# A change to a kernel

A Trainium2 kernel in raw Bass. Each change is traced through the code before it is run; then its result is given, and at the end why.

## The inputs

From the reference program:

~~~python
D_MODEL = 1024
BATCH = 1
SEQ = 512
DEPTH = 1
DEC_BATCH = 8
DEC_SEQ = 1
PAST_LEN = 2048
PAGE_SIZE = 128
HEAD_DIM = 64
GROUP_WIDTH = D_MODEL // 4
A_HEADS = GROUP_WIDTH // HEAD_DIM
NSA_HEADS = GROUP_WIDTH // HEAD_DIM
DSA_HEADS = GROUP_WIDTH // HEAD_DIM
CONV_CH = GROUP_WIDTH
RWKV_W_RANK = 32
RWKV_A_RANK = 32
RWKV_G_RANK = 64
RWKV_DECAY_SCALE = 0.606531
RWKV_GN_EPS = 64e-5
NSA_CMP_BLOCK = 32
NSA_CMP_HIDDEN = 128
NSA_SEL_BLOCK = 64
NSA_TOPN = 16
NSA_LOCAL_BLOCKS = 2
NSA_WINDOW = 512
DSA_TOPK = 256
IDX_HEADS = 4
IDX_DIM = 32
CONV_K = 3
N_EXPERTS = 32
TOP_K = 4
EXPERT_FF = D_MODEL
SWIGLU_LIMIT = 7.0
SWIGLU_ALPHA = 1.702
MOE_MAX_BLOCK = 256
Q_BLOCK = 128
DN_ALPHA = (2 * DEPTH) ** 0.25
DN_BETA = (8 * DEPTH) ** -0.25
NEG_INF = -1e30
FORCE_SCORE = 1e4
A_COLS = 3 * GROUP_WIDTH + RWKV_W_RANK + RWKV_A_RANK + RWKV_G_RANK
B_COLS = GROUP_WIDTH + 6 * HEAD_DIM + 3 * NSA_HEADS
D_COLS = 3 * CONV_CH
IN_COLS = A_COLS + B_COLS + C_COLS + D_COLS
~~~

The reference program's inputs, by name, type and shape:

~~~text
x_prompt: float32 [1, 512, 1024]
x_sample: float32 [8, 1, 1024]
state_rwkv: float32 [1, 8, 4, 64, 64]
state_rwkv_shift: float32 [1, 8, 896]
cache_nsa_cmp: float32 [1, 160, 128, 2, 64]
cache_nsa_slc: float32 [1, 160, 128, 2, 64]
state_nsa_win: float32 [1, 8, 512, 2, 64]
cache_dsa_kv: float32 [1, 160, 128, 2, 64]
cache_dsa_idx: float32 [1, 160, 128, 32]
state_conv: float32 [1, 8, 2, 256]
page_table: int32 [8, 16]
c_prompt: float32 [1, 1024]
c_sample: float32 [8, 1024]
w_ada: float32 [1, 1024, 6144]
b_ada: float32 [1, 6144]
w_in: float32 [1, 1024, 2864]
w_out: float32 [1, 1024, 1024]
ln1_g: float32 [1, 1024]
ln1_b: float32 [1, 1024]
ln2_g: float32 [1, 1024]
ln2_b: float32 [1, 1024]
rwkv_mu: float32 [1, 896]
rwkv_w0: float32 [1, 256]
rwkv_w2: float32 [1, 32, 256]
rwkv_a0: float32 [1, 256]
rwkv_a2: float32 [1, 32, 256]
rwkv_g2: float32 [1, 64, 256]
rwkv_kk: float32 [1, 4, 64]
rwkv_ka: float32 [1, 4, 64]
rwkv_rk: float32 [1, 4, 64]
rwkv_gn_g: float32 [1, 256]
rwkv_gn_b: float32 [1, 256]
nsa_pe: float32 [1, 32, 2, 64]
nsa_w1: float32 [1, 2, 2048, 128]
nsa_w2: float32 [1, 2, 128, 64]
conv_w: float32 [1, 3, 256]
moe_wr: float32 [1, 1024, 32]
moe_br: float32 [1, 32]
moe_wgu: float32 [1, 32, 1024, 2048]
moe_bgu: float32 [1, 32, 2048]
moe_wd: float32 [1, 32, 1024, 1024]
moe_bd: float32 [1, 32, 1024]
~~~

## The kernel

This version passes the check below. Parts that the changes do not touch are left out, as marked.

~~~python
from contextlib import ExitStack
import numpy as np
import concourse.bass as bass
from concourse import mybir
F32 = mybir.dt.float32
I32 = mybir.dt.int32
U32 = mybir.dt.uint32
ALU = mybir.AluOpType
ACT = mybir.ActivationFunctionType
AX = mybir.AxisListType
ds = bass.ds
D = 1024
KD = D // 128
SEQ, DEC = 512, 8
NTOK = SEQ + DEC
HALF = NTOK // 2
NT = SEQ // 128
PAST, PAGE = 2048, 128
HD, GW, HEADS = 64, 256, 4
E, TOPK, FF = 32, 4, 1024
# ... lines 21 to 27 left out
        self.sem, self.n = sem, 0
# ... lines 29 to 32 left out
PIECES = [
# ... lines 34 to 39 left out
def build(nc, io):
    top = ExitStack()
    with top:
        def sem(name):
            return top.enter_context(nc.semaphore(name))
        def sbt(ctx, name, shape, dt=F32):
            return ctx.enter_context(nc.sbuf_tensor(name, shape, dt, side="right"))
        def keep(ctx, name, shape, dt=F32):
            return ctx.enter_context(nc.sbuf_tensor(name, shape, dt, side="left"))
        G = {}
        ps = top.enter_context(nc.psum_tensor("ps", [128, 8, 512], F32))
# ... lines 51 to 53 left out
        G["vlink"] = Chain(sem("vlink"))
        G["alink"] = Chain(sem("alink"))
# ... lines 56 to 62 stand in the diff
            with ExitStack() as a:
                block_ada(nc, io, G, a, sem, sbt)
# ... lines 65 to 93 left out
            block_sample_attention(nc, io, G, c, sem, sbt)
        zctx.close()
# ... lines 96 to 106 stand in the diff
            block_experts(nc, io, G, c, sem, sbt)
        with ExitStack() as c:
            block_combine(nc, io, G, c, sem, sbt)
def block_ada(nc, io, G, ctx, sem, sbt):
    ps, ident, ones, xh, w_ring = G["ps"], G["ident"], G["ones"], G["xh"], G["w_ring"]
    vlink, alink, plink = G["vlink"], G["alink"], G["plink"]
    NP, W = 12, 512
# ... lines 114 to 120 left out
    x_in, c_in, b_in = sem("x_in"), sem("c_in"), sem("b_in")
# ... lines 122 to 126 left out
    with nc.Block() as block:
# ... lines 128 to 148 left out
        def _(pool):
            plink(pool, nc.gpsimd.memset(ident[:], 0.0))
            nc.gpsimd.affine_select(out=ident[:], in_=ident[:], compare_op=ALU.not_equal, fill=1.0, base=0,
                                    pattern=[[-1, 128]], channel_multiplier=1).then_inc(ident_ok, 1)
            nc.gpsimd.memset(ones[:], 1.0).then_inc(ident_ok, 1)
        @block.scalar
        def _(act):
            act.dma_start(mod[:], bass.AP(io["b_ada"].tensor, 0, [[0, 9], [1, 6 * D]])).then_inc(b_in, 16)
            act.wait_ge(c_in, 32)
            act.activation(crow[:], crow[:], ACT.Silu).then_inc(silu_ok, 1)
            act.wait_ge(var_ok, 1)
            act.activation(rstd[:], rstd[:], ACT.Sqrt).then_inc(rstd_ok, 1)
        @block.tensor
        def _(pe):
            pe.wait_ge(ident_ok, 2)
            pe.wait_ge(silu_ok, 1)
            for k in range(KD):
                mm = pe.transpose(ps[:, 0, k * 9:k * 9 + 9], crow[:, k * 128:(k + 1) * 128], ident[0:9, 0:9])
            mm.then_inc(cT_mm, 1)
            pe.wait_ge(cT_ok, 1)
            for j in range(NP):
                pe.wait_ge(ada_in[j % 3], 16 * (j // 3 + 1))
                if j >= 2:
                    pe.wait_ge(ada_ev, j - 1)
                for k in range(KD):
                    mm = pe.matmul(ps[0:9, 1 + j % 2, :], cT[:, k, :], ring[:, j % 3, k, :],
                                   start=(k == 0), stop=(k == KD - 1))
                mm.then_inc(ada_mm, 1)
        @block.vector
        def _(v):
# ... lines 179 to 190 left out
            def evacuate(j):
                v.wait_ge(ada_mm, j + 1)
                one = 1.0 if (j // 2) in (1, 4) else 0.0
                v.scalar_tensor_tensor(mod[:, j * W:(j + 1) * W], ps[0:9, 1 + j % 2, :], one,
                                       mod[:, j * W:(j + 1) * W], ALU.add, ALU.add).then_inc(ada_ev, 1)
# ... lines 196 to 205 left out
def block_proj(nc, io, G, ctx, sem, sbt):
    ps, ident, xh, w_ring, w_in = G["ps"], G["ident"], G["xh"], G["w_ring"], G["w_in"]
# ... lines 208 to 211 left out
    mod_in, h_ok, hT_mm, hT_ok = sem("mod_in"), sem("h_ok"), sem("hT_mm"), sem("hT_ok")
    z_mm, z_ev = sem("z_mm"), [sem("z_ev_v"), sem("z_ev_a")]
    chunks = [(n, i, c) for n, (_, _, cs) in enumerate(PIECES) for i, c in enumerate(cs)]
    last_chunk = {n: max(j for j, (m, _, _) in enumerate(chunks) if m == n) for n in range(len(PIECES))}
    def evac_parts(name):
        kind, i = name[0], name[1:]
# ... lines 218 to 223 left out
        if kind in "ND":
# ... lines 225 to 233 left out
        def _(sp):
            md = G["mod_dram"]
            sp.dma_start(mod_p[:], bass.AP(md.tensor, 0, [[0, 128], [D, 2], [1, D]])).then_inc(mod_in, 16)
            sp.dma_start(mod_s[:], md[1:9, 0:2 * D].rearrange("s (a d) -> s a d", a=2)).then_inc(mod_in, 16)
            for n in range(RING_IN, len(PIECES)):
                c0, w, _ = PIECES[n]
                sp.wait_ge(z_mm, last_chunk[n - RING_IN] + 1)
                sp.dma_start(w_ring[:, n % RING_IN, :, 0:w], io["w_in"][0, :, c0:c0 + w]
                             .rearrange("(k p) n -> p k n", p=128)).then_inc(w_in[n % RING_IN], 16)
# ... lines 243 to 304 left out
def block_rwkv(nc, io, G, ctx, sem, sbt):
    ps, ident, ones = G["ps"], G["ident"], G["ones"]
# ... lines 307 to 310 left out
    first, at = {}, 0
    for name, n in PRM:
        first[name], at = at, at + n
# ... lines 314 to 332 left out
    W, tmp, gg, kk, k2, bk, cum, kapW, nbW = (vec[:, i] for i in range(9))
# ... lines 334 to 378 left out
    with nc.Block() as block:
# ... lines 380 to 668 left out
        def _(v):
            L = lambda i: vlink(v, i)
            TT, TS, STT = v.tensor_tensor, v.tensor_scalar, v.scalar_tensor_tensor
# ... lines 672 to 881 left out
NBLK = DEC * NB_DEC
NX = NBLK + NB_P + 1
def block_compress(nc, io, G, ctx, sem, sbt):
    ps, ident = G["ps"], G["ident"]
# ... lines 886 to 891 left out
    idx = G["blk_idx"]
# ... lines 893 to 895 left out
    xT = sbt(ctx, "xT", [128, 2, 2, NBLK])
# ... lines 897 to 902 left out
    w_in_, pt_in, idx_ok, blk_in, cmp_st, row_out = (sem(n) for n in ("cw_in", "pt_in", "idx_ok", "blk_in", "cmp_st", "row_out"))
    r_mm, r_ev, t_mm, h_mm, g_ok, o_mm = (sem(n) for n in ("r_mm", "r_ev", "ct_mm", "ch_mm", "cg_ok", "co_mm"))
    tv_ev, ta_ev, x_ev = sem("ct_ev_v"), sem("ct_ev_a"), sem("cx_ev")
# ... lines 906 to 935 left out
        def _(pool):
            g = nc.gpsimd
            pool.wait_ge(idx_ok, 1)
            for t in range(4):
                g.indirect_dma_start(blk[:, t, :], None, io["cache_nsa_cmp"][0].rearrange("n (s j) a d -> (n s) (j a d)", s=4),
                                     bass.IndirectOffsetOnAxis(ap=idx[:, t:t + 1], axis=0)).then_inc(blk_in, 16)
# ... lines 942 to 1062 left out
SLC, WIN, DSA = 1, 2, 3
assert SEQ // 64 <= 16 and SEQ <= 512
def block_prompt_attention(nc, io, G, ctx, sem, sbt):
    ps, ident = G["ps"], G["ident"]
# ... lines 1067 to 1091 left out
    s_mm, s_ok, e_ok, p_ok, t_mm, t_ok, o_mm, o_ok = (sem("at_" + n) for n in (
# ... lines 1093 to 1096 left out
    N = len(units)
    ROUNDS = K_SEL // 8
    def nk(i):
        return (i + 1) * 128
# ... lines 1101 to 1120 stand in the diff
                L(g.tensor_scalar(ali[:, s], dist[:], -SLOPES[s], None, ALU.mult))
                L(g.affine_select(out=ali[:, s], in_=ali[:, s], compare_op=ALU.is_ge, fill=BIG, base=384,
                                  pattern=[[-1, 512]], channel_multiplier=1))
            L(g.iota(disti[:, 0:NT * NB_P].rearrange("p (t n) -> p t n", t=NT), pattern=[[128, NT], [-32, NB_P]],
                     base=-31, channel_multiplier=1))
# ... lines 1126 to 1131 left out
            for i in range(NT):
                pool.wait_ge(sc_ok, i + 1)
                L(g.affine_select(out=score[:, 0:nk(i)], in_=score[:, 0:nk(i)], compare_op=ALU.is_ge, fill=BIG,
                                  base=128 * i, pattern=[[-1, nk(i)]], channel_multiplier=1))
# ... lines 1136 to 1143 left out
        def _(pe):
# ... lines 1145 to 1175 left out
            def output(u):
                i, h, b = units[u]
                g, first, last = group(u)
# ... lines 1179 to 1230 left out
        def _(v):
            L = lambda i: vlink(v, i)
            gate = lambda i, h, j: gateR[:, i, 3 * h + j:3 * h + j + 1]
            def tile_start(i):
# ... lines 1235 to 1247 left out
                for h in range(HEADS):
                    n = 4 * i + h
                    v.wait_ge(i_rel, n + 1)
                    if h == 0:
                        if i >= 1:
                            v.wait_ge(selb_ok, i)
                        ins = v.tensor_scalar(score[:, 0:nk(i)], rel[:, n % 2, 0:nk(i)], wiR[:, i, h:h + 1], None, ALU.mult)
# ... lines 1255 to 1297 left out
            def evacuate(u):
                i, h, b = units[u]
                g, _, last = group(u)
                if not last:
                    return
                hb = 64 * (h % 2)
                v.wait_ge(o_mm, u + 1)
                c = (4 if b == DSA else 2) + h // 2
                v.tensor_copy(mixT[hb:hb + 64, c, i * 128:(i + 1) * 128], ps[hb:hb + 64, 4 + g % 2, 0:128])\
                    .then_inc(o_ok, 1)
# ... lines 1308 to 1326 left out
JP, JW = PAST // 64 + 2, SEQ // 64 + 2
# ... lines 1328 to 1331 left out
def block_sample_attention(nc, io, G, ctx, sem, sbt):
    ps, ident, ones, mixT = G["ps"], G["ident"], G["ones"], G["mixT"]
    vlink, alink, plink = G["vlink"], G["alink"], G["plink"]
    kcT, vcR, gateR, wiR, qN, qD, qI, idx = (G[n] for n in ("kcT", "vcR", "gateR", "wiR", "qN", "qD", "qI", "blk_idx"))
# ... lines 1336 to 1351 left out
    bias = scratch(1, 128, 2, JP, 8)
# ... lines 1353 to 1388 left out
    with nc.Block() as block:
# ... lines 1390 to 1567 left out
        def _(act):
            def exp(b, x):
                act.wait_ge(e_in, b + 1)
                nc.scalar.activation(x, x, ACT.Exp).then_inc(e_ok, 1)
            def evacuate(b):
                for g in range(first_chunk[b], first_chunk[b + 1]):
                    act.wait_ge(k_t, g + 1)
                    if g >= 2:
                        act.wait_ge(k_mm, g - 1)
                    nc.scalar.activation(KT[:, g % 2, :], ps[:, 4 + g % 2, :], ACT.Copy).then_inc(k_ev, 1)
            evacuate(0)
            exp(0, Pc)
            evacuate(1)
            exp(1, S[:].rearrange("p t j c -> p (t j c)"))
            evacuate(2)
            exp(2, S[:, :, 0:JW, :].rearrange("p t j c -> p t (j c)"))
            evacuate(3)
            exp(3, S[:].rearrange("p t j c -> p (t j c)"))
        @block.vector
        def _(v):
# ... lines 1588 to 1718 left out
            for b in range(4):
# ... lines 1720 to 1725 left out
                if b >= 2:
# ... lines 1727 to 1747 stand in the diff
    bgu = sbt(ctx, "bgu", [E, 2 * FF])
# ... lines 1749 to 1752 left out
    w_o_in = [sem("r_w_o0"), sem("r_w_o1")]
# ... lines 1754 to 1764 stand in the diff
    rev = sbt(ctx, "rev", [128, E])
    oh = sbt(ctx, "oh", [128, TOPK, NR, E])
    tmp = sbt(ctx, "tmp7", [128, NR, E])
    tops = sbt(ctx, "tops", [128, TOPK, NR])
    col = sbt(ctx, "col7", [128, NR])
# ... lines 1770 to 1783 stand in the diff
    with nc.Block() as block:
        @block.sync
        def _(sp):
# ... lines 1787 to 1789 left out
            sp.dma_start(xin[:, 0:NT, :], io["x_prompt"][0].rearrange("(t p) d -> p t d", p=128)).then_inc(x_in7, 16)
            sp.dma_start(xin[0:DEC, NT, :], io["x_sample"].rearrange("b s d -> (b s) d")).then_inc(x_in7, 16)
            md = G["mod_dram"]
            sp.dma_start(modP[:], bass.AP(md.tensor, 2 * D, [[0, 128], [D, 3], [1, D]])).then_inc(c_in7, 16)
            sp.dma_start(modS[:], md[1:9, 2 * D:5 * D].rearrange("s (a d) -> s a d", a=3)).then_inc(c_in7, 16)
            for i, n in enumerate(("ln1_g", "ln1_b")):
                sp.dma_start(ln1[:, i], bass.AP(io[n].tensor, 0, [[0, 128], [1, D]])).then_inc(c_in7, 16)
            sp.dma_start(wr[:], io["moe_wr"][0].rearrange("(k p) n -> p k n", p=128)).then_inc(w_in_, 16)
            sp.dma_start(br[:], bass.AP(io["moe_br"].tensor, 0, [[0, 128], [1, E]])).then_inc(w_in_, 16)
            sp.dma_start(bgu[:], io["moe_bgu"][0]).then_inc(w_in_, 16)
            for s, t in enumerate(order):
# ... lines 1801 to 1811 stand in the diff
                t = order[s]
# ... lines 1813 to 1822 left out
            def router(s):
                t = order[s]
                r = rows_of(t)
                pe.wait_ge(h_ok, s + 1)
                if s >= 1:
# ... lines 1828 to 1834 stand in the diff
                    m = pe.matmul(ps[0:r, 6, t * E:(t + 1) * E], h2T[:, s % 2, k, 0:r], wr[:, k, :],
                                  start=(k == 0), stop=(k == KD - 1))
# ... lines 1837 to 1847 left out
            pe.wait_ge(rv, 1)
# ... lines 1849 to 1852 left out
            for j in range(NR):
                m = pe.matmul(ps[:, 1, 0:E], ones[:], T1[:, j], start=(j == 0), stop=(j == NR - 1))
            for t in range(NR):
# ... lines 1856 to 1867 stand in the diff
                r = rows_of(t)
                for i in range(2):
                    act.wait_ge(var7, 2 * s + i + 1)
                    act.activation(rstd[0:r], mv[0:r, 1:2], ACT.Sqrt).then_inc(rs7, 1)
                act.wait_ge(t_mm, s + 1)
                act.activation(h2T[:, s % 2, :, 0:r], ps[:, 4:6, :].rearrange("p b (k t) -> p (b k) t", k=4)[:, :, 0:r],
                               ACT.Copy).then_inc(t_ev, 1)
            act.wait_ge(a_ok, 1)
            act.activation(tops[:], tops[:], ACT.Exp).then_inc(ra, 1)
# ... lines 1877 to 1894 left out
        def _(v):
# ... lines 1896 to 1906 left out
            v.wait_ge(x_in7, 32)
# ... lines 1908 to 1917 stand in the diff
                L(v.scalar_tensor_tensor(x, x, DN_ALPHA, hh, ALU.mult, ALU.add))
# ... lines 1919 to 1923 left out
                L(v.scalar_tensor_tensor(hh, x, mv[0:r, 0:1], m[0:r, 2], ALU.subtract, ALU.mult))
# ... lines 1925 to 1935 stand in the diff
            L(TT(logits[:, 0:NT], ps[:, 6, 0:NT * E].rearrange("p (t e) -> p t e", e=E),
                 bb.broadcast_to((128, NT, E)), ALU.add))
# ... lines 1938 to 1949 left out
            v.sem_inc(a_ok, 1)
# ... lines 1951 to 1960 left out
            for k in (1, 2, 3):
                L(TT(tmp[:], oh[:, k], e_(tops[:, k]), ALU.mult))
                L(TT(Gd[:], Gd[:], tmp[:], ALU.add))
            v.sem_inc(rv, 1)
# ... lines 1965 to 2205 stand in the diff
    x1 = sbt(ctx, "x1", [128, NR, D])
    rowsg = sbt(ctx, "rowsg", [128, NR, TOPK, D])
# ... lines 2208 to 2220 left out
    with nc.Block() as block:
        @block.sync
        def _(sp):
            sp.dma_start(bd[:], io["moe_bd"][0]).then_inc(b_in9, 16)
            sp.dma_start(x1[0:DEC, NT, :], G["x2_dram"][SEQ:NTOK]).then_inc(x_in9, 16)
            sp.dma_start(x1[:, 0:NT, :], G["x2_dram"][0:SEQ].rearrange("(t p) d -> p t d", p=128)).then_inc(x_in9, 16)
            md = G["mod_dram"]
            sp.dma_start(g2P[:], bass.AP(md.tensor, 5 * D, [[0, 128], [1, D]])).then_inc(c_in9, 16)
            sp.dma_start(g2S[:], md[1:9, 5 * D:6 * D]).then_inc(c_in9, 16)
            for i, n in enumerate(("ln2_g", "ln2_b")):
                sp.dma_start(ln2[:, i], bass.AP(io[n].tensor, 0, [[0, 128], [1, D]])).then_inc(c_in9, 16)
# ... lines 2232 to 2238 left out
        @block.gpsimd
        def _(pool):
# ... lines 2241 to 2247 stand in the diff
        def _(pe):
            pe.wait_ge(b_in9, 16)
            for s, t in enumerate(order):
                r = rows_of(t)
                if s >= 2:
                    pe.wait_ge(y_rd, s - 1)
                for a in range(2):
                    m = pe.matmul(ps[0:r, 2 * (s % 2) + a, :], GT[:, t * 128:t * 128 + r], bd[:, a * 512:(a + 1) * 512],
                                  start=True, stop=True)
                m.then_inc(y_mm, 1)
        @block.scalar
        def _(act):
            for s, t in enumerate(order):
                act.wait_ge(var9, s + 1)
                act.activation(rstd[0:rows_of(t)], mv[0:rows_of(t), 1:2], ACT.Sqrt).then_inc(rs9, 1)
# ... lines 2263 to 2300 left out
def kernel(**inputs):
# ... lines 2302 to 2304 left out
    arrays, io = {}, {}
# ... lines 2306 to 2308 left out
        io[name] = nc.dram_tensor(f"in_{name}", a.shape, mybir.dt.from_np(a.dtype), kind="ExternalInput").ap()
    for i, (shape, dtype) in enumerate(_OUTS):
        io[f"out{i}"] = nc.dram_tensor(f"out_{i}", shape, mybir.dt.from_np(np.dtype(dtype)),
                                       kind="ExternalOutput").ap()
# ... lines 2313 to 2315 left out
~~~

## The check

Each version is built for the chip and then run in the instruction-level simulator with its race detector on. The run must end, and the outputs must be finite and agree with the reference within bounds. A version can fail by a data race, a semaphore race, a deadlock, NaN or inf, wrong values, a read of memory that it has not written, or a refusal by the build. The simulator fills memory that was never written with NaN and refuses most reads of bytes that still belong to an earlier tile.

## Change 1, to the kernel above

~~~diff
--- before.py
+++ after.py
@@ -56,7 +56,7 @@
         G["plink"] = Chain(sem("plink"))
         G["mod_dram"] = nc.dram_tensor("mod_dram", (9, 6 * D), F32, kind="Internal").ap()
         G["x2_dram"] = nc.dram_tensor("x2_dram", (NTOK, D), F32, kind="Internal").ap()
-        G["outbuf"] = nc.dram_tensor("outbuf", ((MAX_CH + MAX_N) * SLOTS, D), F32, kind="Internal").ap()
+        G["outbuf"] = nc.dram_tensor("outbuf", (NROWS, D), F32, kind="Internal").ap()
         with ExitStack() as c:
             G["xh"] = sbt(c, "xh", [128, NT + 1, D])
             G["w_ring"] = sbt(c, "w_ring", [128, RING_IN, KD, 256])
@@ -96,11 +96,15 @@
         for name, shape, dt in (("slot_i", [128, NT + 1, TOPK], I32),
                                 ("gateW", [128, NT + 1, TOPK], F32),
                                 ("GT", [E, NTOK], F32),
-                                ("tab", [1, 2, E + 1], I32),
-                                ("rowtok", [SLOTS, MAX_CH + AHEAD], I32),
+                                ("tabF", [1, E + 1], I32),
+                                ("tabE", [1, MAX_CH + 1], I32),
+                                ("h2", [128, NR, D], F32),
+                                ("iot", [128, 128], F32),
+                                ("pos", [128, E, NR], F32),
+                                ("rows_left", [128, E], F32),
+                                ("row_id", [128, E], F32),
                                 ("biasT", [128, E, 16], F32)):
             G[name] = keep(top, name, shape, dt)
-        G["h2_dram"] = nc.dram_tensor("h2_dram", (NTOK, D), F32, kind="Internal").ap()
         with ExitStack() as c:
             block_out_router(nc, io, G, c, sem, sbt)
         with ExitStack() as c:
@@ -1101,20 +1105,11 @@
     def group(u):
         i, h, b = units[u]
         return (8 * i + h, b == SLC, b == WIN) if b != DSA else (8 * i + 4 + h, True, True)
-    zero = sbt(ctx, "zero", [SLOTS, D])
-    zero_ok, zero_st = sem("at_zero_ok"), sem("at_zero_st")
     with nc.Block() as block:
-        @block.sync
-        def _(sp):
-            sp.wait_ge(zero_ok, 1)
-            for g in range(E, MAX_CH + 1):
-                sp.dma_start(G["outbuf"][g * SLOTS:(g + 1) * SLOTS], zero[:]).then_inc(zero_st, 16)
-            sp.wait_ge(zero_st, 16 * (MAX_CH + 1 - E))
         @block.gpsimd
         def _(pool):
             g = nc.gpsimd
             L = lambda i: plink(pool, i)
-            g.memset(zero[:], 0.0).then_inc(zero_ok, 1)
             L(g.iota(disti[:], pattern=[[-1, 512]], base=384, channel_multiplier=1))
             L(g.tensor_copy(dist[:], disti[:]))
             for s in range(8):
@@ -1727,21 +1722,22 @@
                     for h in range(HEADS):
                         hb = 64 * (h % 2)
                         L(v.tensor_copy(mixT[hb:hb + 64, (2 if b == 2 else 4) + h // 2, SEQ:NTOK], acc[:, h:32:4]))
-SLOTS = 64
-MAX_CH = (NTOK * TOPK + E * SLOTS) // SLOTS
+SLOTS = 128
+NROWS = NTOK * TOPK
+MAX_CH = NROWS // SLOTS + E
 MAX_N = -(-NTOK // SLOTS)
-AHEAD = 1
 NR = NT + 1
+FAR = 1e6
 def block_out_router(nc, io, G, ctx, sem, sbt):
     ps, ident, ones, mixT = G["ps"], G["ident"], G["ones"], G["mixT"]
     vlink, alink, plink = G["vlink"], G["alink"], G["plink"]
-    slot_i, gateW, GT, tab, rowtok, biasT = (G[n] for n in ("slot_i", "gateW", "GT", "tab", "rowtok", "biasT"))
+    slot_i, gateW, GT, tabF, tabE, biasT = (G[n] for n in ("slot_i", "gateW", "GT", "tabF", "tabE", "biasT"))
+    h2, iot, pos, rows_left, row_id = (G[n] for n in ("h2", "iot", "pos", "rows_left", "row_id"))
     w_out = sbt(ctx, "w_out_s", [128, KD, D])
     xin = sbt(ctx, "xin", [128, NR, D])
     modP = sbt(ctx, "modP", [128, 3, D])
     modS = sbt(ctx, "modS", [DEC, 3, D])
     ln1 = sbt(ctx, "ln1", [128, 2, D])
-    h2 = sbt(ctx, "h2", [128, 2, D])
     h2T = sbt(ctx, "h2T", [128, 2, KD, 128])
     wr = sbt(ctx, "wr", [128, KD, E])
     br = sbt(ctx, "br", [128, E])
@@ -1754,11 +1750,9 @@
     w_in_, x_in7, c_in7, o_mm, o_rd, var7, rs7 = (sem("r_" + n) for n in ("w_in", "x_in", "c_in", "o_mm", "o_rd", "var", "rs"))
     h_ok, t_mm, t_ev, l_mm, x1_st, b_mm = (sem("r_" + n) for n in (
         "h_ok", "t_mm", "t_ev", "l_mm", "x1_st", "b_mm"))
-    h2_st = [sem("r_h2_st0"), sem("r_h2_st1")]
     x1_ok, g_cst, a_ok, rv, rp, ra = (sem("r_" + n) for n in ("x1_ok", "g_cst", "a_ok", "rv", "rp", "ra"))
     strict = sbt(ctx, "strict", [128, 128])
     ioti = sbt(ctx, "ioti", [128, 128], I32)
-    iot = sbt(ctx, "iot", [128, 128])
     toki = sbt(ctx, "toki", [128, NR], I32)
     tokf = sbt(ctx, "tokf", [128, NR])
     valid = sbt(ctx, "valid", [128, NR])
@@ -1770,14 +1764,14 @@
     T1 = sbt(ctx, "T1", [128, NR, E])
     Gd = sbt(ctx, "Gd", [128, NR, E])
     thr = sbt(ctx, "thr", [128, E, MAX_N])
-    edge = sbt(ctx, "edge", [128, MAX_CH + 1])
-    nch = sbt(ctx, "nch", [128, E + 2])
-    cum = sbt(ctx, "cum", [128, 2, E + 2])
+    nch = sbt(ctx, "nch", [128, E])
+    count = sbt(ctx, "count", [128, E])
+    one_e = sbt(ctx, "one_e", [128, E])
+    firstc = sbt(ctx, "firstc", [128, E + 1])
+    base = sbt(ctx, "base", [128, E + 1])
+    whose = sbt(ctx, "whose", [1, MAX_CH + 1, E - 1])
+    whosef = sbt(ctx, "whosef", [1, MAX_CH + 1])
     slotf = sbt(ctx, "slotf", [128, TOPK, NR])
-    GE = sbt(ctx, "GE", [128, TOPK, NR, MAX_CH + 1])
-    HI = sbt(ctx, "HI", [128, TOPK, NR, MAX_CH])
-    lo = sbt(ctx, "lo", [128, TOPK, NR])
-    LO = sbt(ctx, "LO", [128, 2, NR, SLOTS])
     order = [NT] + list(range(NT))
     def rows_of(t):
         return 128 if t < NT else DEC
@@ -1801,11 +1795,7 @@
                 r = rows_of(t)
                 sp.wait_ge(x1_ok, s + 1)
                 sp.dma_start(G["x2_dram"][t * 128:t * 128 + r], xin[0:r, t]).then_inc(x1_st, 16)
-                sp.wait_ge(h_ok, s + 1)
-                sp.dma_start(G["h2_dram"][t * 128:t * 128 + r], h2[0:r, s % 2]).then_inc(h2_st[s % 2], 16)
             sp.wait_ge(x1_st, 16 * NR)
-            sp.wait_ge(h2_st[0], 16 * ((NR + 1) // 2))
-            sp.wait_ge(h2_st[1], 16 * (NR // 2))
         @block.tensor
         def _(pe):
             def out_proj(s):
@@ -1828,7 +1818,7 @@
                     pe.wait_ge(t_ev, s)
                 for k in range(KD):
                     m = pe.transpose(ps[:, 4 + k // 4, (k % 4) * 128:(k % 4) * 128 + r],
-                                     h2[0:r, s % 2, k * 128:(k + 1) * 128], ident[0:r, 0:r])
+                                     h2[0:r, t, k * 128:(k + 1) * 128], ident[0:r, 0:r])
                 m.then_inc(t_mm, 1)
                 pe.wait_ge(t_ev, s + 1)
                 for k in range(KD):
@@ -1856,12 +1846,6 @@
                 r = rows_of(t)
                 m = pe.transpose(ps[0:E, 2 + t // 4, (t % 4) * 128:(t % 4) * 128 + r], Gd[0:r, t], ident[0:r, 0:r])
             m.then_inc(rp, 1)
-            for k in range(TOPK):
-                pe.wait_ge(rv, 2 + k)
-                for t in range(NR):
-                    m = pe.matmul(ps[0:SLOTS, 4, 0:MAX_CH], LO[:, k % 2, t], HI[:, k, t], start=(k == 0 and t == 0),
-                                  stop=(k == TOPK - 1 and t == NR - 1))
-                m.then_inc(rp, 1)
         @block.scalar
         def _(act):
             for s, t in enumerate(order):
@@ -1908,10 +1892,8 @@
             for s, t in enumerate(order):
                 r = rows_of(t)
                 m = modP if t < NT else modS
-                x, hh = xin[0:r, t], h2[0:r, s % 2]
+                x, hh = xin[0:r, t], h2[0:r, t]
                 v.wait_ge(o_mm, s + 1)
-                if s >= 2:
-                    v.wait_ge(h2_st[s % 2], 16 * (s // 2))
                 L(TT(hh.rearrange("p (a n) -> p a n", a=2), ps[0:r, 2 * (s % 2):2 * (s % 2) + 2, :],
                      m[0:r, 0].rearrange("p (a n) -> p a n", a=2), ALU.mult))
                 v.sem_inc(o_rd, 1)
@@ -1925,11 +1907,11 @@
                 L(v.scalar_tensor_tensor(hh, hh, rstd[0:r], m[0:r, 1], ALU.mult, ALU.add))
                 v.sem_inc(h_ok, 1)
             v.wait_ge(b_mm, 1)
-            bT = biasT[:].rearrange("p e (q c s) -> p e q c s", q=4, s=2)
+            bT = biasT[:].rearrange("p e (q s c) -> p e q s c", q=4, s=2)
             for q in range(4):
                 for i in range(2):
                     c = 8 * i + 2 * q
-                    L(v.tensor_copy(bT[:, :, q, :, i], ps[:, 7, c * E:(c + 2) * E].rearrange("p (c e) -> p e c", e=E)))
+                    L(v.tensor_copy(bT[:, :, q, i, :], ps[:, 7, c * E:(c + 2) * E].rearrange("p (c e) -> p e c", e=E)))
             v.wait_ge(g_cst, 1)
             v.wait_ge(l_mm, NR)
             bb = br[:].unsqueeze(1)
@@ -1965,241 +1947,224 @@
             v.wait_ge(rp, 1)
             L(v.tensor_copy(GT[:, 0:512], ps[0:E, 2, :]))
             L(v.tensor_copy(GT[:, SEQ:NTOK], ps[0:E, 3, 0:DEC]))
-            cnt = ps[:, 1, 0:E]
+            L(v.tensor_copy(count[:], ps[:, 1, 0:E]))
             L(v.tensor_scalar(thr[:], iot[:, 0:MAX_N].unsqueeze(1).broadcast_to((128, E, MAX_N)),
                               float(SLOTS), None, ALU.mult))
-            L(TT(thr[:], thr[:], cnt.unsqueeze(2).broadcast_to((128, E, MAX_N)), ALU.is_lt))
-            L(v.tensor_reduce(nch[:, 0:E], thr[:], AX.X, ALU.add))
-            L(v.tensor_scalar(nch[:, 0:E], nch[:, 0:E], 1.0, None, ALU.max))
-            L(v.memset(cum[:], 0.0))
-            L(v.tensor_copy(cum[:, 0, 1:E + 1], nch[:, 0:E]))
-            a = 0
-            for d in (1, 2, 4, 8, 16, 32):
-                L(v.tensor_copy(cum[:, 1 - a, 0:d], cum[:, a, 0:d]))
-                if d < E + 1:
-                    L(TT(cum[:, 1 - a, d:E + 1], cum[:, a, d:E + 1], cum[:, a, 0:E + 1 - d], ALU.add))
-                a = 1 - a
-            F = cum[:, a, 0:E + 1]
-            L(v.tensor_copy(tab[0:1, 0, 0:E + 1], F[0:1]))
-            L(v.tensor_copy(tab[0:1, 1, 0:E], nch[0:1, 0:E]))
-            L(v.memset(tab[0:1, 1, E:E + 1], 1))
-            L(v.tensor_scalar(nch[:, 0:E], F[:, 0:E], float(SLOTS), None, ALU.mult))
-            L(TT(T1[:], ps[:, 0, 0:NR * E].rearrange("p (t e) -> p t e", e=E),
-                 nch[:, 0:E].unsqueeze(1).broadcast_to((128, NR, E)), ALU.add))
+            L(TT(thr[:], thr[:], count[:].unsqueeze(2).broadcast_to((128, E, MAX_N)), ALU.is_lt))
+            L(v.tensor_reduce(nch[:], thr[:], AX.X, ALU.add))
+            L(v.tensor_scalar(nch[:], nch[:], 1.0, None, ALU.max))
+            L(v.memset(one_e[:], 1.0))
+            L(v.memset(firstc[:, 0:1], 0.0))
+            L(v.memset(base[:, 0:1], 0.0))
+            L(v.tensor_tensor_scan(firstc[:, 1:E + 1], one_e[:], nch[:], 0.0, ALU.mult, ALU.add))
+            L(v.tensor_tensor_scan(base[:, 1:E + 1], one_e[:], count[:], 0.0, ALU.mult, ALU.add))
+            L(v.tensor_copy(tabF[:], firstc[0:1]))
+            L(TT(whose[:], firstc[0:1, 1:E].unsqueeze(1).broadcast_to((1, MAX_CH + 1, E - 1)),
+                 iot[0:1, 0:MAX_CH + 1].unsqueeze(2).broadcast_to((1, MAX_CH + 1, E - 1)), ALU.is_le))
+            L(v.tensor_reduce(whosef[:], whose[:], AX.X, ALU.add))
+            L(v.tensor_copy(tabE[:], whosef[:]))
+            rank = ps[:, 0, 0:NR * E].rearrange("p (t e) -> p t e", e=E)
+            L(v.tensor_scalar(tmp[:], T1[:], -FAR, FAR, ALU.mult, ALU.add))
+            L(TT(pos[:].rearrange("p e t -> p t e"), tmp[:], rank, ALU.add))
+            L(v.tensor_scalar(rows_left[:], count[:], tokf[:, 0:1], None, ALU.subtract))
+            L(v.tensor_scalar(row_id[:], base[:, 0:E], tokf[:, 0:1], None, ALU.add))
+            L(TT(T1[:], rank, base[:, 0:E].unsqueeze(1).broadcast_to((128, NR, E)), ALU.add))
             for k in range(TOPK):
                 L(TT(tmp[:], oh[:, k], T1[:], ALU.mult))
                 L(v.tensor_reduce(slotf[:, k], tmp[:], AX.X, ALU.add))
             L(v.tensor_copy(slot_i[:], slotf[:].rearrange("p k t -> p t k")))
-            L(v.tensor_scalar(edge[:], iot[:, 0:MAX_CH + 1], float(SLOTS), None, ALU.mult))
-            kt = lambda x: x.rearrange("p k t b -> p (k t) b")
-            sl = slotf[:].rearrange("p k t -> p (k t)")
-            L(TT(kt(GE[:]), edge[:].unsqueeze(1).broadcast_to((128, TOPK * NR, MAX_CH + 1)),
-                 sl.unsqueeze(2).broadcast_to((128, TOPK * NR, MAX_CH + 1)), ALU.is_le))
-            L(TT(kt(HI[:]), kt(GE[:])[:, :, 0:MAX_CH], kt(GE[:])[:, :, 1:MAX_CH + 1], ALU.subtract))
-            L(v.tensor_reduce(lo[:].rearrange("p k t -> p (k t)"), kt(GE[:]), AX.X, ALU.add))
-            lf = lo[:].rearrange("p k t -> p (k t)")
-            L(v.tensor_scalar(lf, lf, -1.0, -float(SLOTS), ALU.add, ALU.mult))
-            L(TT(lf, lf, sl, ALU.add))
-            L(TT(tokf[:], tokf[:], valid[:], ALU.mult))
-            for k in range(TOPK):
-                L(TT(HI[:, k], HI[:, k], tokf[:].unsqueeze(2).broadcast_to((128, NR, MAX_CH)), ALU.mult))
-                if k >= 2:
-                    v.wait_ge(rp, k)
-                L(TT(LO[:, k % 2], iot[:, 0:SLOTS].unsqueeze(1).broadcast_to((128, NR, SLOTS)),
-                     lo[:, k].unsqueeze(2).broadcast_to((128, NR, SLOTS)), ALU.is_equal))
-                v.sem_inc(rv, 1)
-            v.wait_ge(rp, 1 + TOPK)
-            L(v.memset(rowtok[:, MAX_CH:MAX_CH + AHEAD], 0))
-            L(v.tensor_copy(rowtok[:, 0:MAX_CH], ps[0:SLOTS, 4, 0:MAX_CH]))
 NQ = 4
-OFF = NQ - 1
 def block_experts(nc, io, G, ctx, sem, sbt):
-    ps, ident, tab, rowtok, biasT = (G[n] for n in ("ps", "ident", "tab", "rowtok", "biasT"))
-    wgu = sbt(ctx, "wgu", [128, NQ, KD, 2, 256])
+    ps, tabF, tabE, biasT, h2, iot, pos, rows_left, row_id = (G[n] for n in (
+        "ps", "tabF", "tabE", "biasT", "h2", "iot", "pos", "rows_left", "row_id"))
+    wgu = sbt(ctx, "wgu", [128, KD, 2 * FF])
     wd = sbt(ctx, "wd", [128, KD, D])
-    xg = sbt(ctx, "xg", [SLOTS, D])
-    gidx = sbt(ctx, "gidx", [SLOTS, 1], I32)
+    pick = sbt(ctx, "pick", [128, NR, SLOTS])
     xT = sbt(ctx, "xTm", [128, KD, SLOTS])
-    gs = sbt(ctx, "gs", [128, NQ, 256])
-    hx = sbt(ctx, "hx", [128, 2, 4, SLOTS])
+    gt = sbt(ctx, "gt", [128, 2, 2, SLOTS])
+    up = sbt(ctx, "up", [128, 2, 2, SLOTS])
     sg = sbt(ctx, "sg", [128, 2, 2, SLOTS])
     aT = sbt(ctx, "aT", [128, KD, SLOTS])
-    orow = sbt(ctx, "orow", [128, 512])
+    orow = sbt(ctx, "orow", [128, D])
+    bias = sbt(ctx, "bias", [128, 16])
+    over = sbt(ctx, "over", [128, 1])
+    oidx = sbt(ctx, "oidx", [128, 1], I32)
     gu_in = [sem(f"m_gu_in{i}") for i in range(NQ)]
     d_in = [sem(f"m_d_in{i}") for i in range(NQ)]
-    pe_go, pool_go = sem("m_pe_go"), sem("m_pool_go")
-    x_in, x_idx, x_t, x_ev = (sem("m_" + n) for n in ("x_in", "x_idx", "x_t", "x_ev"))
-    gu_mm, gu_ev, t_mm, t_rd, sg_in, sg_ok, a_ok = (sem("m_" + n) for n in (
-        "gu_mm", "gu_ev", "t_mm", "t_rd", "sg_in", "sg_ok", "a_ok"))
-    v_own = sem("m_v_own")
-    d_mm, r_ev, r_st, first_ok = (sem("m_" + n) for n in ("d_mm", "r_ev", "r_st", "first_ok"))
-    def expert_loop(eng, body):
-        with eng.Fori(0, E) as e:
-            F0 = eng.value_load(tab[0:1, 0, ds(e, 1)], min_val=0, max_val=MAX_CH - 1)
-            N = eng.value_load(tab[0:1, 1, ds(e, 1)], min_val=1, max_val=MAX_N)
-            with eng.Fori(0, N) as j:
-                body(e, F0 + j)
+    pick_ok, x_mm, x_ev = sem("m_pick_ok"), sem("m_x_mm"), sem("m_x_ev")
+    gu_mm, bank_mm, bank_rd, gt_ok, sg_ok, a_ok = (sem("m_" + n) for n in (
+        "gu_mm", "bank_mm", "bank_rd", "gt_ok", "sg_ok", "a_ok"))
+    d_mm, o_ev, idx_ok, o_st, o_free, v_own = (sem("m_" + n) for n in ("d_mm", "o_ev", "idx_ok", "o_st", "o_free", "v_own"))
+    pe_go, act_go, pool_go = sem("m_pe_go"), sem("m_act_go"), sem("m_pool_go")
     with nc.Block() as block:
         @block.sync
         def _(sp):
             def weights(e, F=None):
-                for p in range(NQ):
+                for q in range(NQ):
+                    if F is not None and q < NQ - 1:
+                        sp.wait_ge(gu_mm, F * (NQ - 1) + q)
+                    elif F is not None:
+                        sp.wait_ge(bank_mm, F * 4)
+                    sp.dma_start(wgu[:, 2 * q:2 * q + 2, :], io["moe_wgu"][0, ds(e, 1), q * 256:q * 256 + 256, :]
+                                 .rearrange("a (k p) n -> p (a k) n", p=128)).then_inc(gu_in[q], 16)
+                for q in range(NQ):
                     if F is not None:
-                        sp.wait_ge(gu_mm, F * NQ + p)
-                    for s in range(2):
-                        c = s * FF + p * 256
-                        sp.dma_start(wgu[:, p, :, s], io["moe_wgu"][0, ds(e, 1), :, c:c + 256]
-                                     .rearrange("a (k p) n -> p (a k) n", p=128)).then_inc(gu_in[p], 16)
-                if F is None:
-                    sp.wait_ge(x_in, 32)
-                for p in range(NQ):
-                    if F is not None:
-                        sp.wait_ge(d_mm, F * NQ + p)
-                    sp.dma_start(wd[:, 2 * p:2 * p + 2, :], io["moe_wd"][0, ds(e, 1), p * 256:p * 256 + 256, :]
-                                 .rearrange("a (k p) n -> p (a k) n", p=128)).then_inc(d_in[p], 16)
-            sp.wait_ge(x_in, 16)
+                        sp.wait_ge(d_mm, F * NQ + q)
+                    sp.dma_start(wd[:, 2 * q:2 * q + 2, :], io["moe_wd"][0, ds(e, 1), q * 256:q * 256 + 256, :]
+                                 .rearrange("a (k p) n -> p (a k) n", p=128)).then_inc(d_in[q], 16)
             weights(0)
             with sp.Fori(1, E) as e:
-                weights(e, sp.value_load(tab[0:1, 0, ds(e, 1)], min_val=1, max_val=MAX_CH))
+                weights(e, sp.value_load(tabF[0:1, ds(e, 1)], min_val=1, max_val=MAX_CH))
         @block.gpsimd
         def _(pool):
-            total = pool.value_load(tab[0:1, 0, E:E + 1], min_val=E, max_val=MAX_CH)
-            def gather(idx):
-                nc.gpsimd.indirect_dma_start(xg[:], None, G["h2_dram"], bass.IndirectOffsetOnAxis(ap=idx, axis=0))\
-                    .then_inc(x_in, 16)
-            gather(rowtok[:, 0:1])
-            pool.wait_ge(first_ok, 1)
-            pool.dma_start(G["outbuf"][(MAX_CH + 1) * SLOTS:(MAX_CH + 2) * SLOTS, 0:512], orow[0:SLOTS, :]).then_inc(r_st, 16)
-            with pool.Fori(1, total + 1) as g:
-                pool.wait_ge(x_t, g)
-                nc.gpsimd.tensor_copy(gidx[:], rowtok[:, ds(g, 1)]).then_inc(x_idx, 1)
-                pool.wait_ge(x_idx, g)
+            total = pool.value_load(tabF[0:1, E:E + 1], min_val=E, max_val=MAX_CH)
+            pool.sem_inc(o_free, 1)
+            with pool.Fori(0, total) as g:
+                pool.wait_ge(idx_ok, g + 1)
+                pool.wait_ge(o_ev, 2 * g + 4)
                 pool.sem_inc(pool_go, 1)
-                gather(gidx[:, 0:1])
-                pool.wait_ge(r_ev, g + 1)
-                for s in range(2):
-                    pool.dma_start(G["outbuf"][ds((g - 1) * SLOTS, SLOTS), s * 512:(s + 1) * 512], orow[64 * s:64 * s + 64, :])\
-                        .then_inc(r_st, 16)
-            pool.wait_ge(r_st, total * 32 + 16)
-            pool.sem_inc(pool_go, 1)
+                nc.gpsimd.indirect_dma_start(G["outbuf"], bass.IndirectOffsetOnAxis(ap=oidx[:, 0:1], axis=0), orow[:], None,
+                                             bounds_check=NROWS - 1, oob_is_err=False).then_inc(o_st, 16)
+                pool.wait_ge(o_st, 16 * g + 16)
+                pool.sem_inc(o_free, 1)
         @block.tensor
         def _(pe):
-            def turn_tokens():
+            def pick_tokens():
                 for k in range(KD):
-                    m = pe.transpose(ps[:, 4, k * SLOTS:(k + 1) * SLOTS], xg[:, k * 128:(k + 1) * 128],
-                                     ident[0:SLOTS, 0:SLOTS])
-                m.then_inc(x_t, 1)
-            def gate_up(p, e, g):
-                pe.wait_ge(gu_in[p], 32 * e + 32)
-                pe.wait_ge(gu_ev, g * NQ + p + 1)
+                    for t in range(NR):
+                        r = 128 if t < NT else DEC
+                        m = pe.matmul(ps[:, 4 + k // 4, (k % 4) * SLOTS:(k % 4 + 1) * SLOTS],
+                                      h2[0:r, t, k * 128:(k + 1) * 128], pick[0:r, t, :], start=(t == 0), stop=(t == NR - 1))
+                m.then_inc(x_mm, 1)
+            def gate_up(q, e, g):
+                pe.wait_ge(gu_in[q], 16 * e + 16)
                 pe.sem_inc(pe_go, 1)
-                for k in range(KD):
+                for k in (2 * q, 2 * q + 1):
+                    for b in range(4):
+                        if k == 0:
+                            pe.wait_ge(bank_rd, 4 * g + b + 1)
+                            pe.sem_inc(pe_go, 1)
+                        for c in range(4):
+                            f = (c // 2) * FF + (2 * b + c % 2) * 128
+                            m = pe.matmul(ps[:, b, c * SLOTS:(c + 1) * SLOTS], wgu[:, k, f:f + 128], xT[:, k, :],
+                                          start=(k == 0 and c == 0), stop=(k == KD - 1), skip_group_check=True)
+                        if k == KD - 1:
+                            m.then_inc(bank_mm, 1)
+                if q < NQ - 1:
+                    m.then_inc(gu_mm, 1)
+            def down(q, e, g):
+                pe.wait_ge(d_in[q], 16 * e + 16)
+                pe.wait_ge(a_ok, 4 * g + q + 3)
+                pe.sem_inc(pe_go, 1)
+                for k in (2 * q, 2 * q + 1):
                     for s in range(2):
-                        m = pe.matmul(ps[64 * s:64 * s + 64, p % 2, 0:256], xT[:, k, :], wgu[:, p, k, s, :],
-                                      start=(k == 0), stop=(k == KD - 1))
-                m.then_inc(gu_mm, 1)
-            def turn_hidden(p, g):
-                pe.wait_ge(gu_ev, g * NQ + p + 3)
-                pe.wait_ge(t_rd, g * NQ + p + 1)
-                pe.sem_inc(pe_go, 1)
-                for i in range(2):
-                    m = pe.transpose(ps[:, 2 + p % 2, i * 128:(i + 1) * 128], gs[:, p, i * 128:(i + 1) * 128], ident[:])
-                m.then_inc(t_mm, 1)
-            def down(p, e, g):
-                pe.wait_ge(d_in[p], 16 * e + 16)
-                pe.wait_ge(a_ok, g * NQ + p + 1)
-                pe.sem_inc(pe_go, 1)
-                for k in (2 * p, 2 * p + 1):
-                    for s in range(2):
-                        m = pe.matmul(ps[64 * s:64 * s + 64, 6, :], aT[:, k, :], wd[:, k, s * 512:(s + 1) * 512],
+                        m = pe.matmul(ps[:, 6 + s, :], aT[:, k, :], wd[:, k, s * 512:(s + 1) * 512],
                                       start=(k == 0), stop=(k == KD - 1))
                 m.then_inc(d_mm, 1)
-            def chunk(e, g):
-                pe.wait_ge(x_ev, g + 1)
-                gate_up(0, e, g)
-                gate_up(1, e, g)
-                turn_hidden(0, g)
-                gate_up(2, e, g)
-                turn_hidden(1, g)
-                gate_up(3, e, g)
-                load_next(e + 1)
-                turn_hidden(2, g)
-                turn_hidden(3, g)
-                pe.wait_ge(r_ev, g + 1)
-                for p in range(NQ):
-                    down(p, e, g)
-                    if p == 2:
-                        pe.wait_ge(x_in, 16 * g + 32)
-                        pe.sem_inc(pe_go, 1)
-                        turn_tokens()
-            pe.sem_inc(gu_mm, OFF)
-            pe.sem_inc(d_mm, OFF)
-            pe.wait_ge(x_in, 16)
-            turn_tokens()
-            entry = [nc.alloc_registers(f"expert_{n}", engines=[pe.engine]) for n in ("first", "chunks")]
-            def load_next(e):
-                nc.regs_mov(entry[0], pe.value_load(tab[0:1, 0, ds(e, 1)], min_val=0, max_val=MAX_CH))
-                nc.regs_mov(entry[1], pe.value_load(tab[0:1, 1, ds(e, 1)], min_val=1, max_val=MAX_N))
-            nc.regs_mov(entry[0], 0)
-            nc.regs_mov(entry[1], pe.value_load(tab[0:1, 1, 0:1], min_val=1, max_val=MAX_N))
-            with pe.Fori(0, E) as e:
-                F0 = pe.snap(entry[0], min_val=0, max_val=MAX_CH - 1)
-                N = pe.snap(entry[1], min_val=1, max_val=MAX_N)
-                with pe.Fori(0, N) as j:
-                    chunk(e, F0 + j)
+            pe.sem_inc(gu_mm, NQ - 2)
+            pe.sem_inc(d_mm, NQ - 1)
+            total = pe.value_load(tabF[0:1, E:E + 1], min_val=E, max_val=MAX_CH)
+            entry = nc.alloc_registers("expert", engines=[pe.engine])
+            nc.regs_mov(entry, 0)
+            pe.wait_ge(pick_ok, 1)
+            pick_tokens()
+            with pe.Fori(0, total) as g:
+                e = pe.snap(entry, min_val=0, max_val=E - 1)
+                pe.wait_ge(x_ev, 2 * g + 2)
+                pe.sem_inc(pe_go, 1)
+                for q in range(NQ):
+                    gate_up(q, e, g)
+                pe.wait_ge(pick_ok, g + 2)
+                pe.sem_inc(pe_go, 1)
+                pick_tokens()
+                nc.regs_mov(entry, pe.value_load(tabE[0:1, ds(g + 1, 1)], min_val=0, max_val=E - 1))
+                pe.wait_ge(o_ev, 2 * g + 2)
+                for q in range(NQ):
+                    down(q, e, g)
         @block.scalar
         def _(act):
-            act.sem_inc(gu_ev, 2)
             def turned():
-                nc.scalar.activation(xT[:].rearrange("p k t -> p (k t)"), ps[:, 4, :], ACT.Copy).then_inc(x_ev, 1)
-            def evacuate(p, g):
-                act.wait_ge(gu_mm, g * NQ + p + 1 + OFF)
-                nc.scalar.activation(gs[:, p, :], ps[:, p % 2, 0:256], ACT.Copy).then_inc(gu_ev, 1)
-            def sigmoid(p, g):
-                act.wait_ge(sg_in, g * NQ + p + 1)
-                nc.scalar.activation(sg[:, p % 2], hx[:, p % 2, 0::2, :], ACT.Sigmoid, scale=1.702).then_inc(sg_ok, 1)
-            def chunk(e, g):
-                evacuate(0, g)
-                evacuate(1, g)
-                sigmoid(0, g)
-                evacuate(2, g)
-                sigmoid(1, g)
-                evacuate(3, g)
-                sigmoid(2, g)
-                sigmoid(3, g)
-                act.wait_ge(x_t, g + 2)
+                for i in range(2):
+                    nc.scalar.activation(xT[:, 4 * i:4 * i + 4, :].rearrange("p k t -> p (k t)"), ps[:, 4 + i, :], ACT.Copy)\
+                        .then_inc(x_ev, 1)
+            act.sem_inc(a_ok, 2)
+            nc.scalar.preload_act_table(ACT.Sigmoid)
+            total = act.value_load(tabF[0:1, E:E + 1], min_val=E, max_val=MAX_CH)
+            act.wait_ge(x_mm, 1)
+            turned()
+            with act.Fori(0, total) as g:
+                for b in range(4):
+                    act.wait_ge(gt_ok, 4 * g + b + 1)
+                    act.wait_ge(a_ok, 4 * g + b + 1)
+                    act.sem_inc(act_go, 1)
+                    nc.scalar.activation(sg[:, b % 2], gt[:, b % 2], ACT.Sigmoid, scale=1.702).then_inc(sg_ok, 1)
+                act.wait_ge(x_mm, g + 2)
+                act.sem_inc(act_go, 1)
                 turned()
-            act.wait_ge(x_t, 1)
-            turned()
-            expert_loop(act, chunk)
+                act.wait_ge(o_free, g + 1)
+                act.wait_ge(d_mm, 4 * g + 4 + NQ - 1)
+                act.sem_inc(act_go, 1)
+                nc.scalar.activation(orow[:, 0:512], ps[:, 6, :], ACT.Copy).then_inc(o_ev, 1)
         @block.vector
         def _(v):
-            TT = v.tensor_tensor
-            v.sem_inc(t_rd, 2)
-            v.sem_inc(r_ev, 1)
-            v.memset(orow[:], 0.0).then_inc(first_ok, 1)
-            def activate(p, e, g):
-                q = g * NQ + p
-                h = hx[:, p % 2]
-                b = biasT[:, ds(e, 1), 4 * p:4 * p + 4].rearrange("p a c -> p (a c)").unsqueeze(2).broadcast_to((128, 4, SLOTS))
-                v.wait_ge(t_mm, q + 1)
-                TT(h, ps[:, 2 + p % 2, 0:256].rearrange("p (a n) -> p a n", a=4), b, ALU.add).then_inc(t_rd, 1)
-                v.wait_ge(t_rd, q + 3)
-                v.tensor_scalar(h, h, 7.0, None, ALU.min).then_inc(sg_in, 1)
-                v.wait_ge(sg_in, q + 1)
-                v.tensor_scalar(h[:, 1::2, :], h[:, 1::2, :], -7.0, 1.0, ALU.max, ALU.add).then_inc(v_own, 1)
-                v.wait_ge(v_own, 2 * q + 1)
-                TT(h[:, 1::2, :], h[:, 1::2, :], h[:, 0::2, :], ALU.mult).then_inc(v_own, 1)
-                v.wait_ge(v_own, 2 * q + 2)
-                v.wait_ge(sg_ok, q + 1)
-                TT(aT[:, 2 * p:2 * p + 2, :], h[:, 1::2, :], sg[:, p % 2], ALU.mult).then_inc(a_ok, 1)
-            def chunk(e, g):
-                for p in range(NQ):
-                    activate(p, e, g)
-                v.wait_ge(d_mm, g * NQ + NQ + OFF)
-                v.wait_ge(r_st, 32 * g + 16)
-                v.tensor_copy(orow[:], ps[:, 6, :]).then_inc(r_ev, 1)
-            expert_loop(v, chunk)
+            TT, TS = v.tensor_tensor, v.tensor_scalar
+            iota5 = iot[:].unsqueeze(1).broadcast_to((128, NR, SLOTS))
+            def choose(e, n):
+                p5 = pos[:, ds(e, 1), :].rearrange("p a t -> p (a t)")
+                TT(pick[:], iota5, p5.unsqueeze(2).broadcast_to((128, NR, SLOTS)), ALU.is_equal).then_inc(pick_ok, 1)
+                v.wait_ge(pick_ok, n)
+                TS(p5, p5, -float(SLOTS), None, ALU.add).then_inc(v_own, 1)
+            OWN = 13
+            v.sem_inc(bank_rd, 4)
+            v.sem_inc(o_ev, 2)
+            total = v.value_load(tabF[0:1, E:E + 1], min_val=E, max_val=MAX_CH)
+            choose(0, 1)
+            with v.Fori(0, total) as g:
+                e = v.value_load(tabE[0:1, ds(g, 1)], min_val=0, max_val=E - 1)
+                en = v.value_load(tabE[0:1, ds(g + 1, 1)], min_val=0, max_val=E - 1)
+                v.tensor_copy(bias[:], biasT[:, ds(e, 1), :].rearrange("p a c -> p (a c)")).then_inc(v_own, 1)
+                v.wait_ge(x_mm, g + 1)
+                v.wait_ge(v_own, OWN * g + 1)
+                choose(en, g + 2)
+                left, row = rows_left[:, ds(e, 1)], row_id[:, ds(e, 1)]
+                v.wait_ge(o_free, g + 1)
+                TS(over[:], left, 0.0, FAR, ALU.is_le, ALU.mult).then_inc(v_own, 1)
+                v.wait_ge(v_own, OWN * g + 4)
+                TT(oidx[:], over[:], row, ALU.add).then_inc(idx_ok, 1)
+                TS(left, left, -float(SLOTS), None, ALU.add).then_inc(v_own, 1)
+                v.wait_ge(idx_ok, g + 1)
+                TS(row, row, float(SLOTS), None, ALU.add).then_inc(v_own, 1)
+                def clamp(b):
+                    v.wait_ge(bank_mm, 4 * g + b + 1)
+                    if b >= 2:
+                        v.wait_ge(a_ok, 4 * g + b + 1)
+                    for i in range(2):
+                        ins = TS(gt[:, b % 2, i], ps[:, b, i * SLOTS:(i + 1) * SLOTS], bias[:, 4 * b + i:4 * b + i + 1], 7.0,
+                                 ALU.add, ALU.min)
+                    ins.then_inc(gt_ok, 1)
+                    for i in range(2):
+                        ins = TS(up[:, b % 2, i], ps[:, b, (2 + i) * SLOTS:(3 + i) * SLOTS],
+                                 bias[:, 4 * b + 2 + i:4 * b + 3 + i], 7.0, ALU.add, ALU.min)
+                    ins.then_inc(bank_rd, 1)
+                def hidden(b):
+                    u, h = up[:, b % 2], gt[:, b % 2]
+                    v.wait_ge(bank_rd, 4 * g + b + 5)
+                    TS(u, u, -7.0, 1.0, ALU.max, ALU.add).then_inc(v_own, 1)
+                    v.wait_ge(v_own, OWN * g + 2 * b + 7)
+                    TT(u, u, h, ALU.mult).then_inc(v_own, 1)
+                    v.wait_ge(v_own, OWN * g + 2 * b + 8)
+                    v.wait_ge(sg_ok, 4 * g + b + 1)
+                    TT(aT[:, 2 * b:2 * b + 2, :], u, sg[:, b % 2], ALU.mult).then_inc(a_ok, 1)
+                clamp(0)
+                clamp(1)
+                hidden(0)
+                clamp(2)
+                hidden(1)
+                clamp(3)
+                hidden(2)
+                hidden(3)
+                v.wait_ge(d_mm, 4 * g + 4 + NQ - 1)
+                v.tensor_copy(orow[:, 512:D], ps[:, 7, :]).then_inc(o_ev, 1)
 def block_combine(nc, io, G, ctx, sem, sbt):
     ps, vlink = G["ps"], G["vlink"]
     slot_i, gateW, GT = G["slot_i"], G["gateW"], G["GT"]
@@ -2241,7 +2206,7 @@
             for s, t in enumerate(order):
                 r = rows_of(t)
                 for k in range(TOPK):
-                    nc.gpsimd.indirect_dma_start(rowsg[0:r, s, k], None, G["outbuf"][0:(MAX_CH + 1) * SLOTS],
+                    nc.gpsimd.indirect_dma_start(rowsg[0:r, s, k], None, G["outbuf"],
                                                  bass.IndirectOffsetOnAxis(ap=slot_i[0:r, t, k:k + 1], axis=0))\
                         .then_inc(g_in[s], 16)
         @block.tensor
~~~

### Trace

1. The hunks in order.
- `outbuf` becomes `(NROWS, D)`.
- Kept tensors: `tab`/`rowtok` leave. `tabF`, `tabE`, `h2`, `iot`, `pos`, `rows_left` and `row_id` enter, and `h2_dram` goes.
- Prompt attention loses the zero stores.
- Constants: `SLOTS` 128, `NROWS` 2080, `MAX_CH` 16+32=48, `MAX_N` 5.
- Router: `h2` is indexed by `t`, the `h2_st` stores and waits go, and the `LO`/`HI` matmuls go.
- The `biasT` order changes, and the tables are rebuilt with scans.
- Experts are rewritten: one-hot gather in banks 4-5, gate/up in banks 0-3, down in banks 6-7, bounded scatter.
- Combine gathers from the whole `outbuf`.

2. Router `h2`. Each pass writes `h2[0:r, t]`, a distinct slice, so dropping the `h2_st` reuse wait loses nothing. The transpose still follows `pe.wait_ge(h_ok, s + 1)`. Tile NT has only rows 0..7, and the gather uses `h2[0:r, t]` with `r = DEC`, so unwritten rows stay unread.

3. Can 48 chunks overflow? The sum of floor(count/128) is at most 16, plus one per expert gives 48. `tabE` has 49 columns and the largest index is g+1=48. `whose` counts firstc[1..31] <= c, so the value is at most 31. An expert with count 0 has nch 1 by the max, and its chunk is all out of range. The scans take `one_e` as multiplier and produce inclusive sums in columns 1..32, with column 0 set to zero by memset.

4. Positions. A chosen token gets 0+rank, any other 1e6+rank, exact in fp32. `T1` is overwritten only after pos is built and after `rp`. `tokf[:, 0:1]` was the token id put in the old row table, so for tile 0 it is the partition number, since the removed multiply by `valid` came later. The lines that form it are left out, but the old gather needed this meaning. rows_left = count-p and row_id = base+p agree with slot = base+rank.

5. Is every gathered `outbuf` row written? Chunk j of an expert writes base+128j+p where count-p-128j > 0. Over all experts that covers 0..2079 once. Elsewhere `over` is 1e6, beyond `bounds_check=NROWS - 1`, and `oob_is_err=False` skips it. The removed zeros are not needed, and valid indices within one scatter are unique.

6. Bias layout. For q, i the copy takes columns 8i+2q and 8i+2q+1 of the bank into biasT[4q+2i+c]. Clamp reads 4b+i for gate and 4b+2+i for up. Weight column f = (c//2)*FF+(2b+c%2)*128 matches: c=0,1 gate, c=2,3 up. The activation is min 7, then max -7 plus 1 for up, as before.

7. PSUM accumulation in banks 0-3. Only `k == 0 and c == 0` starts. Four column groups share the bank. The Trainium skill's PSUM page says a starting matmul clears the bits over the whole bank and quadrants, and matmuls without it overwrite where a bit is clear. c=1..3 at k=0 overwrite, and k=1..7 add. In banks 4-5 each k group finishes its five t passes before the next starts, so clearing bits harms no open sum.

8. Weight reuse. gu_mm starts at 2 and gets 3 per chunk. Piece q of chunk F-1 brings it to 2+3(F-1)+q+1 = 3F+q, the waited value. Piece 3 waits bank_mm 4F. d_mm starts at 3, and piece q gives 4F+q. For F=1: 3, 4, 5, then 4; down 4..7. Each matches. `gu_in` gets one DMA per expert with the next issued after use, so 16e+16 is unambiguous.

9. Bank reads. bank_rd starts at 4; chunk g-1's clamp(b) gives 4g+b+1, what PE waits. For g=0 these are 1..4. hidden waits 4g+b+5, its own clamp's count. Banks 4-5: PE waits x_ev 2g+2, both copies, before the next pick. Banks 6-7: PE waits o_ev 2g+2, which is the initial 2 at g=0, and both evacuations afterwards. VectorE and ScalarE read 7 and 6, different banks.

10. a_ok starts at 2. hidden n (n=4g+b) brings n+3. Sigmoid n waits n+1, so hidden n-2 is finished and sg is free. Down waits 4g+q+3. clamp(2), clamp(3) wait 4g+b+1, which proves hidden(b-2) finished and therefore its sigmoid read gt. clamp(0) of the next chunk follows the d_mm wait, which depends on every hidden. aT is protected by that wait too. Can the starting increment and VectorE's be confused? VectorE's first comes after `sg_ok`, later than the scalar's `sem_inc`.

11. v_own: 1 from choose(0,1); each chunk adds bias, choose, over, left, row, and 8 in hidden, 13 = `OWN`. At g=0: bias 2, choose 3, over 4 (waited 4), left 5, row 6, hidden(0) 7 and 8 (waited 7, 8). hidden(3) gives 13 and 14, waited 13 and 14. At g=1 bias makes 15, over 17=13+4. The over, bias and pos values are therefore fenced before their reads, which matters because the VectorE page says program order does not make a read-after-write safe.

12. Pick and xT. choose(en, g+2) waits x_mm g+1, so PE has read the old pick. PE waits pick_ok g+2. The scalar overwrites xT after x_mm g+2; the gate/up matmuls precede that pick, and the tensor-engine page has matmuls complete in program order. At the last trip en=31, its pos is already below zero or near 1e6, so the extra pick is zeros and its PSUM is finite.

13. Output. orow and oidx: o_free starts at 1 and rises after `o_st` reaches 16g+16. VectorE waits g+1 before oidx and orow, the scalar before orow. The pool waits idx_ok g+1 and o_ev 2g+4. Could o_ev for chunk g+1 fill chunk g's count? Both writers need o_free g+2 first, so no.

14. Cycle check. VectorE's pick for g+1 needs x_mm g+1, its own v_own count, and the waits of VectorE's previous trip, the last of them d_mm for chunk g-1. PE's gate/up needs earlier clamps, the weights counted in `gu_in` and the scalar's xT copies counted in `x_ev`. The scalar's turned() needs PE's pick, which is issued before down. SP's weights for F need chunk F-1, whose weights are already issued. No cycle appears.

15. Operands. The clamps take one PSUM tensor plus an SBUF pointer scalar; the pool touches no PSUM; matmul outputs stay in one bank, 128 or 512 columns. wgu is 64 KiB as before. h2 adds 20 KiB of kept space while 8 KiB of router h2 and the GE/HI/LO group leave. The total cannot be formed, but the visible tensors leave space.

16. The riskiest new access is the scatter from `orow` through `oidx`, closed by `pool.wait_ge(o_ev, 2 * g + 4)` and the `o_free` waits. Residual risk is in builder acceptance of the scan, the preload call and the bounded scatter. The forecast is that the version passes.

Verdict before the run: it passes the check (chance of passing: 77 in 100).

### Result

The version passed the check. It also gave the right result on a Trainium2 chip.

## Why change 1 passed

A near version was refused by the build:

~~~text
negative_wait: it waits on a semaphore against a negative constant, or a register that may be negative, for which a chip waits for ever: leave such a wait out: ['SP_tmp_7518', 'SP_tmp_7526', 'SP_tmp_7548', 'SP_tmp_7556', 'SP_tmp_7564']
~~~

From that version to this one:

~~~diff
--- before.py
+++ after.py
@@ -2003,5 +2003,5 @@
                 for q in range(NQ):
                     if F is not None and q < NQ - 1:
-                        sp.wait_ge(gu_mm, F * (NQ - 1) - (NQ - 2 - q))
+                        sp.wait_ge(gu_mm, F * (NQ - 1) + q)
                     elif F is not None:
                         sp.wait_ge(bank_mm, F * 4)
@@ -2010,5 +2010,5 @@
                 for q in range(NQ):
                     if F is not None:
-                        sp.wait_ge(d_mm, F * NQ - (NQ - 1 - q))
+                        sp.wait_ge(d_mm, F * NQ + q)
                     sp.dma_start(wd[:, 2 * q:2 * q + 2, :], io["moe_wd"][0, ds(e, 1), q * 256:q * 256 + 256, :]
                                  .rearrange("a (k p) n -> p (a k) n", p=128)).then_inc(d_in[q], 16)
@@ -2062,4 +2062,6 @@
                                       start=(k == 0), stop=(k == KD - 1))
                 m.then_inc(d_mm, 1)
+            pe.sem_inc(gu_mm, NQ - 2)
+            pe.sem_inc(d_mm, NQ - 1)
             total = pe.value_load(tabF[0:1, E:E + 1], min_val=E, max_val=MAX_CH)
             entry = nc.alloc_registers("expert", engines=[pe.engine])
@@ -2101,5 +2103,5 @@
                 turned()
                 act.wait_ge(o_free, g + 1)
-                act.wait_ge(d_mm, 4 * g + 4)
+                act.wait_ge(d_mm, 4 * g + 4 + NQ - 1)
                 act.sem_inc(act_go, 1)
                 nc.scalar.activation(orow[:, 0:512], ps[:, 6, :], ACT.Copy).then_inc(o_ev, 1)
@@ -2162,5 +2164,5 @@
                 hidden(2)
                 hidden(3)
-                v.wait_ge(d_mm, 4 * g + 4)
+                v.wait_ge(d_mm, 4 * g + 4 + NQ - 1)
                 v.tensor_copy(orow[:, 512:D], ps[:, 7, :]).then_inc(o_ev, 1)
 def block_combine(nc, io, G, ctx, sem, sbt):
~~~

The easiest place to break was the weight reload in `weights(e, F)`, where each wait value is built from the register `F`. The passing lines add only a non-negative constant: `sp.wait_ge(gu_mm, F * (NQ - 1) + q)` and `sp.wait_ge(d_mm, F * NQ + q)`. `pe.sem_inc(gu_mm, NQ - 2)` and `pe.sem_inc(d_mm, NQ - 1)` raise the counts by 2 and 3 to match. The readers of `d_mm` on ScalarE and VectorE carry `+ NQ - 1`.

The near version subtracted instead: `NQ - 2 - q` (2, 1, 0) and `NQ - 1 - q` (3, 2, 1, 0). Five of these subtract something, two on `gu_mm` and three on `d_mm`, and the message lists five `SP_tmp` names, so those are likely the waits.

With `min_val=1` the real values start at 3-2=1 and 4-3=1, never negative. The build refused them all the same. The rule, from the message, is that a wait on a register that may be negative is refused. Why the bound of `F` was not credited is not shown. Both forms order the same events: piece q of chunk F-1 before its reload.

The trace in hindsight. The forecast was right. Step 8 decided the ordering: 2+3(F-1)+q+1 = 3F+q and 3+4(F-1)+q+1 = 4F+q recount correctly, with 3, 4, 5, then 4, and 4..7 at F=1. It did not ask why the counts start at 2 and 3, so the refusal that those starts avoid went unseen, and step 16 named the scatter as the riskiest access. Step 4 rested on left-out lines for `tokf`, and step 15 guessed at the space total. The result settles those doubts and the builder's acceptance of the scan, the preload and the bounded scatter.

To carry over. When a wait value is computed from a loaded register, check besides its count that it is written without subtracting a constant, even where the real minimum stays positive; starting the semaphore higher, with every other waiter shifted alike, keeps the same order.
